# A change to a kernel

A Trainium2 kernel in raw Bass. Each change is traced through the code before it is run; then its result is given, and at the end why.

## The inputs

From the reference program:

~~~python
D_MODEL = 1024
BATCH = 1
SEQ = 256
DEPTH = 2
CHUNK = 64
N_A_LAYERS = DEPTH // 2
N_B_LAYERS = DEPTH - N_A_LAYERS
EPS = 1e-6
MA_HEADS = 8
MA_QK = 64
MA_V = D_MODEL // MA_HEADS
MA_CONV = 4
MA_QK_COLS = 2 * MA_HEADS * MA_QK
MA_PROJ = MA_QK_COLS + 2 * D_MODEL + 2 * MA_HEADS
SB_HEADS = 16
SB_DIM = D_MODEL // SB_HEADS
SB_BLOCK = 128
PEER_HEADS = 8
PEER_NKEYS = 128
PEER_EXPERTS = PEER_NKEYS * PEER_NKEYS
PEER_QDIM = 256
PEER_TOPK = 16
PEER_BLOCK = 128
N_EVEN = (DEPTH + 1) // 2
N_ODD = DEPTH // 2
DIFF_HEADS = 4
DIFF_QK_DIM = 64
DIFF_V_DIM = 2 * DIFF_QK_DIM
ATTN_Q_BLOCK = 128
MOBA_HEADS = 4
MOBA_HEAD_DIM = 128
MOBA_BLOCK = 256
MOBA_TOPK = 3
MOBA_Q_CHUNK = 64
DIFF_QK_W = DIFF_HEADS * 2 * DIFF_QK_DIM
DIFF_V_W = DIFF_HEADS * DIFF_V_DIM
MOBA_W = MOBA_HEADS * MOBA_HEAD_DIM
HY_IN_W = 2 * DIFF_QK_W + DIFF_V_W + 3 * MOBA_W
HY_MIX_W = DIFF_V_W + MOBA_W
GLA_HEADS = 4
GLA_K_W = D_MODEL // 2
GLA_V_W = D_MODEL
GLA_DK = GLA_K_W // GLA_HEADS
LN_EPS = 1e-5
def setup_inputs(seed=0):
    out = dict(first_inputs(seed))
    for name, value in second_inputs(seed + 1).items():
        if name != "x":
            out[name + "_2"] = value
    return out
def setup_inputs(seed=0):
    import zlib
    import numpy as np
    out = dict(_drawn_inputs(seed))
    spreads = {}
    factors = {'ada_b': 3.009,
     'norm_mix_g': 5.918,
     'norm_ffn_g': 4.028,
     'ma_hnorm_g': 7.322,
     'kv_ada_b': 8.0,
     'kv_norm_g': 7.892,
     'k_norm_g': 8.0,
     'sb_q_norm_g': 8.0,
     'diff_lambda_2': 2.998,
     'diff_subln_2': 30.19,
     'gla_b_gate_2': 8.0,
     'gla_norm_2': 26.594}
    for name, (base, spread) in spreads.items():
        noise = np.random.default_rng([zlib.crc32(name.encode()), seed]).standard_normal(out[name].shape)
        drawn = base * np.exp(spread * noise) if base else spread * noise
        out[name] = jnp.asarray(drawn.astype(out[name].dtype))
    for name, factor in factors.items():
        out[name] = (out[name] * factor).astype(out[name].dtype)
    return out
~~~

## The kernel

This version passes the check below. Parts that the changes do not touch are left out, as marked.

~~~python
import math
import numpy as np
import concourse.bass as bass
from concourse import mybir
from concourse.alu_op_type import AluOpType as ALU
from contextlib import ExitStack
D = 1024
T = 256
TB = T // 128
RING = 4
SPLITS = 4
EPS = 1e-6
# ... lines 13 to 27 left out
    BOUNDS.append((_pattern, len(KINDS), len(KINDS) + len(_pattern) * _n))
    for _kind in _pattern * _n:
        (POS if _kind == "s" else ADA_POS).append(len(KINDS))
        KINDS.append(_kind)
ADA_ROWS = len(ADA_POS) // 8
TAIL = 3
SPLIT_TURNS = (0, 1, 2, 4, 5, 6, 7, 8)
NORMS = {"mix0": (0, 0, 1), "ffn0": (1, 3, 4), "kv": (2, 8, 9), "mix1": (3, 6, 7), "ffn1": (4, 11, 12)}
LN_TURNS = {6: 0, 7: 1, 8: 2}
CHUNK_GROUPS = ((0, 1), (1, 2), (2, 4), (4, 6), (6, 8))
GROUPS = len(CHUNK_GROUPS)
OUT_GROUPS = [4 if n == 3 else GROUPS for n in range(9)]
SRC_PARTS = {0: 3, 1: 5, 2: 5, 4: 5}
GATE_ROW = (2, 5, 10, 13)
HEAD, BODY = 28, 24
STEP_AT = [j for j in range(52, 125) if (j - 52) % 8 != 7]
STEPS_BY = [sum(at <= j for at in STEP_AT) for j in range(128)]
FIRST_STEP = STEP_AT[0]
EARLY = 51
EXP_AT = 14
def slot(pos):
    return pos % RING
def full(pos):
    return 16 * (pos // RING + 1)
def stride(positions, first, step, times):
    d = positions[first + step] - positions[first]
    assert d % RING == 0 and all(positions[first + step * i] == positions[first] + d * i for i in range(times))
    return d
def build(nc, io, out):
    fp32 = mybir.dt.float32
    fp32r = mybir.dt.float32r
    u32 = mybir.dt.uint32
    fp16 = mybir.dt.float16
    ACT = mybir.ActivationFunctionType
    AX = mybir.AxisListType
    pe, act, dve, pool, sp = nc.tensor, nc.scalar, nc.vector, nc.gpsimd, nc.sync
    ctx = ExitStack()
    with ctx:
        def sem(name):
            return ctx.enter_context(nc.semaphore(name))
        def sbuf(name, shape, dtype=fp32):
            return ctx.enter_context(nc.sbuf_tensor(name, shape, dtype))
# ... lines 70 to 76 stand in the diff
        with nc.sbuf_tensor("step_places", [128, 2, 2, 4, 128], fp16) as step_places, nc.sbuf_tensor("pick_parts", [128, 64, 2, 4, 2], fp16) as pr_parts:
            pass
        hidden = sbuf("hidden_split", [128, 3, 2, T], fp32r)
        mods = sbuf("mods", [128, ADA_ROWS, 8])
# ... lines 81 to 92 stand in the diff
        normed_low = arena[:, 0:2 * D].rearrange("p (c t) -> p c t", t=T)
        normed_tok = arena[:, 3 * D:5 * D].rearrange("p (c t) -> p c t", t=T)
        HIGH, REST = 0, 1
        class Place:
            def __init__(self, start=COMMON, end=ROUTE + 768):
                self.at, self.end = start, end
            def __call__(self, *shape, parts=128):
                n = int(np.prod(shape))
                v = arena[0:parts, self.at:self.at + n]
                self.at += n
                assert self.at <= self.end, self.at
                if len(shape) == 2:
                    v = v.rearrange("p (a b) -> p a b", b=shape[1])
                elif len(shape) == 3:
                    v = v.rearrange("p (a b c) -> p a b c", b=shape[1], c=shape[2])
                elif len(shape) == 4:
                    v = v.rearrange("p (a b c d) -> p a b c d", b=shape[1], c=shape[2], d=shape[3])
                return v
        class Chain:
            def __init__(self, eng, name):
                self.eng, self.sem, self.n = eng, sem(name), 0
            def __call__(self, *instructions):
# ... lines 115 to 117 left out
                self.eng.wait_ge(self.sem, self.n)
        after_dve = Chain(dve, "dve_step_done")
# ... lines 120 to 122 left out
        consts_in = sem("consts_in")
# ... lines 124 to 154 left out
        activated_ready = sem("activated_ready")
        product_ready = sem("product_ready")
        halves_summed = sem("wide_halves_summed")
        halves_copied = sem("second_halves_copied")
# ... lines 159 to 172 left out
        def first_of(bank):
            return ps[:, bank, 0:T]
        def second_of(bank):
            return ps[:, bank, T:2 * T]
        def splits_until(eng, n):
            eng.wait_ge(split_ready, n)
        def high(n, i=0, step=1):
# ... lines 180 to 183 left out
            act.activation(wsplit[:, n % SPLITS, HIGH, :], ring[:, slot(POS[n]), :], ACT.Copy).then_inc(high_ready, 1)
# ... lines 185 to 187 left out
        def rest(eng, n, i=0, step=1):
            eng.wait_ge(high_ready, i * step + (n + 1))
            w = wsplit[:, n % SPLITS]
            eng.tensor_tensor(w[:, REST, :], ring[:, slot(POS[n]), :], w[:, HIGH, :].bitcast(fp32), ALU.subtract).then_inc(split_ready, 1)
# ... lines 192 to 196 left out
        def chunk_split(turn, c):
            for m, (first, _) in enumerate(CHUNK_GROUPS):
                if turn is not None and c == first:
# ... lines 200 to 215 left out
        def lin_rows(n0, bank, turn=None, tail=False, split=None, split0=0, between=None, bank_free=None, rows_of=lambda part, c: hTsplit[:, part, c, :]):
# ... lines 217 to 295 left out
        def gate_w_act(src):
            act.activation(gate_w(HIGH), src, ACT.Copy).then_inc(gate_w_high, 1)
# ... lines 298 to 340 left out
        def turn_act(n):
            for c0, c1 in CHUNK_GROUPS:
                act.wait_ge(turned, 4 * n + c0 // 2 + 1)
                act.activation(hTsplit[:, HIGH, c0:c1], turned_group(c0, c1), ACT.Copy).then_inc(turned_out, 1)
# ... lines 345 to 465 left out
        def ln_sum_dve(tb, columns, bank=0):
# ... lines 467 to 472 left out
        def ln_part_dve(tb, half, bank=0):
# ... lines 474 to 481 left out
        def layer_norm_dve(k, done_tiles, n0, bank=0):
# ... lines 483 to 578 left out
        def silu_row_act(bank):
            act.wait_ge(silu_spread, 1)
            act.activation(silu_row[:], ps[:, bank:bank + 2, :].rearrange("p a b -> p (a b)"), ACT.Copy).then_inc(silu_row_ready, 1)
# ... lines 582 to 594 left out
        def gate_down0_sp():
            sp.wait_ge(ada_used, 104)
            gate_in_sp(1, edge_b)
# ... lines 598 to 600 left out
        def gate_peer1_sp():
            sp.wait_ge(pr_built, 2 * STEPS)
            gate_in_sp(3, edge_b)
        def gate_spread_pe(k, bank):
            row = GATE_ROW[k]
            pe.wait_ge(mod_ready, row + 1)
            for c in range(8):
                mm = pe.matmul(ps[:, bank + c // 4, (c % 4) * 128:(c % 4 + 1) * 128], mods[:, row, c:c + 1].broadcast_to([128, 128]), ident[:],
                               start=True, stop=True)
            mm.then_inc(gate_spread, 1)
        def gate_act(k, bank, dst):
            act.wait_ge(gate_spread, 1)
            act.activation(dst, ps[:, bank:bank + 2, :].rearrange("p a b -> p (a b)"), ACT.Copy).then_inc(gate_ready, 1)
        PAIRS = 6
        def up_bank(j):
            return 2 + j if j < 2 else 4 + j % 3
        def up_tile(j):
            return j if j < 2 else 2 * j - 2
        def split_wait(n0, p, i):
            pe.wait_ge(split_ready, i * (2 * PAIRS) + (n0 + p + 1))
        halves_before = 42
        def dense_pe(n0, n, jbefore, turn_n):
            def up(j, p, i, wait, turn=None):
                split_wait(n0, p, i)
                if wait:
                    pe.wait_ge(activated_ready, i * PAIRS + (jbefore + j - 2))
                w = wsplit[:, (n0 + p) % SPLITS]
                for c in range(8):
                    chunk_split(turn, c)
                    if j == n - 1:
                        mm = passes(first_of(up_bank(j)), lambda part: w[:, part, c * 128:(c + 1) * 128], lambda part: hTsplit[:, part, c, :], c == 0, c == 7)
                    else:
                        mm = wide_passes(up_bank(j), lambda part: w[:, part, c * 128:(c + 1) * 128], hTsplit[:, :, c, :], c == 0, c == 7)
                mm.then_inc(tiles_used, 1)
            def down(j, p, i, start):
                split_wait(n0, p, i)
                pe.wait_ge(hidden_ready, i * PAIRS + (jbefore + j + 1))
                w = wsplit[:, (n0 + p) % SPLITS]
                for b in range(TB):
                    for half in range(2):
                        mm = passes(ps[:, 2 * b + half, :], lambda part: hidden[:, j % 3, part, b * 128:(b + 1) * 128],
# ... lines 642 to 649 left out
            def turn(i, first):
                for j in range(PAIRS):
                    up(j + 2, 2 + 2 * j, i, not first or j >= 1)
                    if first and j == 0:
                        pe.wait_ge(activated_ready, jbefore + 2)
                    down(j, 3 + 2 * j, i, first and j == 0)
# ... lines 656 to 664 left out
        def dense_act(n0, n, jbefore, pbefore):
            def split_high(p, i):
                high(n0 + p, i, 2 * PAIRS)
            def second_half(j, i, wait):
# ... lines 669 to 671 left out
                if j == n - 1:
                    act.activation(activated[:, j % 3, :], first_of(up_bank(j)), ACT.Relu).then_inc(halves_copied, 1)
                else:
                    act.activation(activated[:, j % 3, :], second_of(up_bank(j)), ACT.Copy).then_inc(halves_copied, 1)
            def hidden_top(j, i, wait):
# ... lines 677 to 679 left out
                act.activation(hidden[:, j % 3, HIGH, :], activated[:, j % 3, :], ACT.Copy).then_inc(hidden_high, 1)
# ... lines 681 to 701 left out
        def dense_dve(n0, n, jbefore, pbefore, beside):
            def split_rest(p, i):
                rest(dve, n0 + p, i, 2 * PAIRS)
            def summed(j, i):
                dve.wait_ge(halves_copied, i * PAIRS + (halves_before + pbefore + j + 1))
                a = activated[:, j % 3, :]
                dve.tensor_tensor(a, a, first_of(up_bank(j)), ALU.add).then_inc(activated_ready, 1)
# ... lines 709 to 716 left out
            def step(j, splits, i):
                summed(j, i)
# ... lines 719 to 735 left out
            dve.wait_ge(halves_copied, halves_before + pbefore + n)
# ... lines 737 to 739 left out
        acts_early = arena[:, 0:EARLY * T].rearrange("p (t j) -> p t j", j=EARLY)
        acts_late = arena[:, EARLY * T:ROUTE].rearrange("p (t j) -> p t j", j=128 - EARLY)
        activated = edge_a.rearrange("p (a t) -> p a t", a=3)
# ... lines 743 to 778 left out
        def mlstm_pool():
# ... lines 780 to 782 left out
            for dst, src in ((ml_wg, io["ml_wg"]), (ml_bif, io["ml_bif"]), (ml_conv_w, io["ml_conv_w"]), (ml_mask, io["ml_mask"]),
                             (ml_sel, io["ml_sel"]), (ml_pick, io["ml_pick"]), (ml_hnorm, io["ml_hnorm"])):
# ... lines 785 to 879 left out
        def mlstm_act():
# ... lines 881 to 883 left out
            act.activation(ml_gate_w(HIGH), ml_gate_src(), ACT.Copy).then_inc(gate_w_high, 1)
# ... lines 885 to 891 left out
            def tap(c):
                act.wait_ge(tiles_used, ML_T + c + 1)
                act.activation(ml_y[:, c % 2, :], ps[:, QK_BANK[c], 0:T], ACT.Copy, scale=ml_conv_w[:, c, 3:4]).then_inc(ml_tap, 1)
# ... lines 895 to 915 left out
            act.activation(ml_cols, ps[:, 6, 0:16].rearrange("p (a h) -> p a h", a=2), ACT.Copy).then_inc(ml_cols_ready, 1)
# ... lines 917 to 924 left out
            def out_high(h):
# ... lines 926 to 928 left out
                act.activation(mlstm_out(HIGH, h), ml_x[:, h % 2], ACT.Copy).then_inc(ml_xh, 1)
# ... lines 930 to 939 left out
            for tb in range(TB):
                act.activation(ml_v[:, tb], ps[:, 2 * tb:2 * tb + 2, :].rearrange("p a b -> p (a b)"), ACT.Copy).then_inc(ml_v_r, 1)
# ... lines 942 to 965 left out
        def mlstm_dve():
            dve.wait_ge(silu_c_ready, 1)
            for a in range(16):
# ... lines 969 to 977 left out
                elif a == 8:
# ... lines 979 to 981 left out
                elif a == 9:
# ... lines 983 to 1071 left out
                if h == 7:
                    two_out(0)
                rest(dve, ML_T + 18 + h)
                gated(h)
                if h == 5:
                    rstd(0)
            variance(1)
            rest(dve, ML_O + 2)
            two_out(2)
            rstd(1)
            rest(dve, ML_O + 3)
            rest(dve, ML_O + 4)
            two_out(4)
            rest(dve, ML_O + 5)
            two_out(6)
            rest(dve, ML_O + 6)
            scale_dve("ffn0")
# ... lines 1089 to 1095 stand in the diff
        BLOCKS = ((0, 2, 16, 0), (2, 2, 8, 32), (4, 12, 4, 48))
        assert all(any(a0 <= a < a0 + na and b < nb for a0, na, nb, _ in BLOCKS) for a in range(16) for b in range(16) if (a + 1) * (b + 1) <= 16)
        PAIRS_KEPT = 96
        pr_cand, pr_c2 = pr(TB, 8, PAIRS_KEPT), pr(TB, PAIRS_KEPT)
        pr_g, pr_e = pr(TB, 8, 16), pr(TB, 8, 16)
        pr_pos, pr_half = pr(TB, 8, 16).bitcast(u32), pr(2, TB * 128).bitcast(u32)
        pr_halff = ps[:, 0, :].rearrange("p (n a c) -> p n a c", n=2, a=TB)
        pr_eq = pr(2, TB * 128, 16)
        pr_block, pr_mix = pr(3, TB * 128), pr(2, TB * 128)
        pr_shift, pr_mask = pr(TB * 128).bitcast(u32), pr(TB * 128).bitcast(u32)
        pr_sel = pr(2, TB, 128)
        pr_sum = pr(2, TB * 8)
        pr_iota = edge_a[:, 0:64].bitcast(fp16)
        pr_places = edge_a[:, 64:64 + 2 * T].bitcast(fp16).rearrange("p (q n a d) -> p q n a d", n=2, a=4, d=2)
# ... lines 1110 to 1116 stand in the diff
             "onehots_ready", "weighted_onehots_ready", "routing_built", "done_tiles_weighted",
             "routing_kept", "tile_weighted"))
        def step_weights(q):
            return ps[:, q % 3, :].rearrange("p (a j) -> p a j", a=STEP)
        def with_step(j):
            return STEP_AT.index(j) if j in STEP_AT else None
# ... lines 1123 to 1129 stand in the diff
            if not isinstance(i, int):
                return acts_late[:, :, bass.ds(i * BODY + (j - EARLY), 1)].rearrange("p t a -> p (t a)")
            return acts_early[:, :, j] if j < EARLY else acts_late[:, :, j - EARLY]
# ... lines 1133 to 1139 stand in the diff
            tq, tu, td = FIRST[f"peer{l}q"], FIRST[f"up{l}"], FIRST[f"down{l}"]
            turn_pe(turn)
            def score(s):
                pe.wait_ge(pr_q_out, 16 * l + s + 1)
                if s >= 2:
                    pe.wait_ge(pr_s_out, 16 * l + s - 1)
                for tb in range(TB):
                    mm = pe.matmul(ps[:, 2 + s % 2, tb * 128:(tb + 1) * 128], pr_q[:, s % 2, tb * 128:(tb + 1) * 128],
                                   pr_sk[:, s % 2, :], start=True, stop=True)
                mm.then_inc(pr_scored, 1)
            first_two_cols(tq, ps[:, 0, 0:T], ps[:, 1, 0:T], turn)
            pe.wait_ge(pr_par, 32 * (l + 1))
            score(0)
            for s in range(2, 16):
                pe.wait_ge(pr_q_out, 16 * l + s - 1)
                lin_cols(tq + s, ps[:, s % 2, 0:T])
                score(s - 1)
            def up(j):
                if j >= 3:
                    pe.wait_ge(activated_ready, 128 * l + j - 2)
                if j - 3 >= FIRST_STEP:
                    pe.wait_ge(pr_weighted, weighted_count(l, j - 3))
                if wide(j):
# ... lines 1163 to 1169 left out
            def routing(q):
# ... lines 1171 to 1175 left out
                for a in range(STEP):
                    for part in range(2):
                        mm = pe.matmul(ps[:, q % 3, 128 * a:128 * a + 128], step_places[:, q % 2, 0, a, :], step_weights_in[:, q % 2, part, a, :],
# ... lines 1179 to 1223 left out
        def peer_act(l, turn, norm, scaled):
            tq, tu, td = FIRST[f"peer{l}q"], FIRST[f"up{l}"], FIRST[f"down{l}"]
            rms_act(2 * l + 1, tq)
            modulated_turn_act(turn, norm, scaled)
            high(tq + 2)
            def scores_out(s):
                act.wait_ge(pr_scored, 16 * l + s + 1)
                if s >= 2:
                    act.wait_ge(pr_topped, 16 * l + s - 1)
                act.activation(pr_s[:, s % 2], ps[:, 2 + s % 2, 0:T].rearrange("p (a n) -> p a n", a=2), ACT.Copy).then_inc(pr_s_out, 1)
            for s in range(16):
                act.wait_ge(tiles_used, tq + s + 1)
                if s >= 2:
                    act.wait_ge(pr_scored, 16 * l + s - 1)
                act.activation(pr_q[:, s % 2, :], ps[:, s % 2, 0:T], ACT.Copy).then_inc(pr_q_out, 1)
                high(tq + s + 3)
                if s:
# ... lines 1241 to 1247 stand in the diff
                    act.activation(acts(j), acts(j), ACT.Gelu).then_inc(activated_ready, 1)
                    return
                kept, bank = STEP * STEPS_BY[j], ps[:, 4 + j % 3]
                if kept:
                    step = act.activation(bank[:, 0:kept], bank[:, 0:kept], ACT.Gelu)
                if kept < T:
                    step = act.activation(acts(j)[:, kept:T], bank[:, kept:T], ACT.Gelu)
                step.then_inc(activated_ready, 1)
                high(tu + j + 3)
            def hidden_top(j, i=0):
                if not (isinstance(i, int) and j < 3):
                    act.wait_ge(tiles_used, i * BODY + (td + j - 2))
                act.activation(hidden[:, j % 3, HIGH, :], acts(j, i), ACT.Copy).then_inc(hidden_high, 1)
            def hidden_first(j):
                act.wait_ge(pr_routed, STEPS * (l + 1))
                act.wait_ge(pr_built, STEPS * (l + 1))
                hidden_top(j)
            def keep(q):
                act.wait_ge(pr_routed, STEPS * l + q + 1)
                act.activation(acts_late[:, STEP * q:STEP * q + STEP, STEP_AT[q] - EARLY:], step_weights(q)[:, :, STEP_AT[q]:], ACT.Copy).then_inc(pr_kept, 1)
# ... lines 1268 to 1270 left out
            for j in range(128):
# ... lines 1272 to 1280 left out
                if j == HEAD + 3:
                    act.wait_ge(pr_cols_t, l + 1)
                    for n in range(2):
                        src = ps[:, 2, T * n:T * n + T].rearrange("p (q a) -> p q a", a=STEP).unsqueeze(3).broadcast_to([128, STEPS, STEP, 2])
                        act.activation(pr_places[:, :, n], src, ACT.Copy).then_inc(pr_cols_out, 1)
# ... lines 1286 to 1295 left out
                        hidden_top(3 + k, i)
            for j in range(3 + 5 * BODY, 128):
                high(td + j)
                hidden_top(j)
        def peer_dve(l, turn):
            tq, tu, td = FIRST[f"peer{l}q"], FIRST[f"up{l}"], FIRST[f"down{l}"]
            norm_turn_dve(turn, normed_low)
            rests_dve(tq)
            dve.wait_ge(pr_par, 32 * (l + 1))
            def both(f):
                after_dve(*[f(tb) for tb in range(TB)])
            def top16(src, spare, val, idx):
                both(lambda tb: dve.max(val(tb)[:, 0:8], src(tb)))
                both(lambda tb: dve.max_index(idx(tb)[:, 0:8], val(tb)[:, 0:8], src(tb)))
                both(lambda tb: dve.match_replace(spare(tb), val(tb)[:, 0:8], src(tb), -3.0e38))
                both(lambda tb: dve.max(val(tb)[:, 8:16], spare(tb)))
                both(lambda tb: dve.max_index(idx(tb)[:, 8:16], val(tb)[:, 8:16], spare(tb)))
            for s in range(16):
# ... lines 1314 to 1320 stand in the diff
                    last = dve.tensor_tensor(pr_cand[:, tb, :, at:at + na * nb].rearrange("p h (a b) -> p h a b", b=nb),
                                             v[:, :, 0, a0:a0 + na].unsqueeze(3).broadcast_to([128, 8, na, nb]),
                                             v[:, :, 1, 0:nb].unsqueeze(2).broadcast_to([128, 8, na, nb]), ALU.add)
            after_dve(last)
            for h in range(8):
                top16(lambda tb: pr_cand[:, tb, h], lambda tb: pr_c2[:, tb], lambda tb: pr_g[:, tb, h], lambda tb: pr_pos[:, tb, h])
            g = pr_g.rearrange("p a h k -> p (a h) k")
            e = pr_e.rearrange("p a h k -> p (a h) k")
            dve.tensor_tensor(e, g, g[:, :, 0].unsqueeze(2).broadcast_to([128, 16, 16]), ALU.subtract).then_inc(pr_exp_in, 1)
            flat = pr_pos.rearrange("p a h k -> p (a h k)")
            m1, m2, place = pr_block[:, 0], pr_block[:, 1], pr_block[:, 2]
            after_dve(dve.tensor_copy(place, flat))
            after_dve(dve.tensor_scalar(m1, place, float(BLOCKS[1][3]), None, ALU.is_ge), dve.tensor_scalar(m2, place, float(BLOCKS[2][3]), None, ALU.is_ge))
            after_dve(dve.tensor_tensor(pr_mix[:, 0], m1, m2, ALU.add),
                      dve.scalar_tensor_tensor(out=pr_mix[:, 1], in0=m1, scalar=2.0, in1=m2, op0=ALU.mult, op1=ALU.add))
            after_dve(dve.tensor_scalar(pr_shift, pr_mix[:, 0], -1.0, 4.0, ALU.mult, ALU.add),
                      dve.tensor_scalar(pr_mask, pr_mix[:, 1], -4.0, 15.0, ALU.mult, ALU.add))
            after_dve(dve.tensor_tensor(pr_half[:, 0], flat, pr_shift, ALU.logical_shift_right),
                      dve.tensor_tensor(pr_half[:, 1], flat, pr_mask, ALU.bitwise_and))
            after_dve(dve.tensor_copy(pr_halff, pr_half.rearrange("p n (a c) -> p n a c", a=2)))
            first = pr_halff[:, 0].rearrange("p a c -> p (a c)")
            after_dve(dve.scalar_tensor_tensor(out=first, in0=m1, scalar=-2.0, in1=first, op0=ALU.mult, op1=ALU.add))
            after_dve(dve.scalar_tensor_tensor(out=first, in0=m2, scalar=-6.0, in1=first, op0=ALU.mult, op1=ALU.add))
            for n in range(2):
                idx = pr_idxf.rearrange("p t (h a) k -> p t h a k", a=2)[:, :, :, n, :]
                at = pr_halff[:, n].rearrange("p t (h k) -> p t h k", h=8)
                for a in range(16):
                    last = dve.scalar_tensor_tensor(out=pr_eq[:, n, :, a].rearrange("p (t h k) -> p t h k", t=TB, h=8), in0=at, scalar=float(a),
                                                    in1=idx[:, :, :, a].unsqueeze(3).broadcast_to([128, TB, 8, 16]), op0=ALU.is_equal, op1=ALU.mult)
                after_dve(last)
                after_dve(dve.tensor_reduce(pr_sel[:, n].rearrange("p a c -> p (a c)"), pr_eq[:, n], AX.X, ALU.add))
            dve.wait_ge(pr_exp, l + 1)
            after_dve(dve.tensor_reduce(pr_sum[:, 0], e, AX.X, ALU.add))
            after_dve(dve.reciprocal(pr_sum[:, 1], pr_sum[:, 0]))
            dve.tensor_tensor(g, e, pr_sum[:, 1].unsqueeze(2).broadcast_to([128, 16, 16]), ALU.mult).then_inc(pr_chosen, 1)
            def up_rest(j):
                rest(dve, tu + j)
                if HEAD <= j < HEAD + 16 and (j - HEAD) % 2:
# ... lines 1359 to 1365 stand in the diff
                dve.wait_ge(activated_ready, 128 * l + STEP_AT[q])
                early, late = acts_early[:, tokens, :], acts_late[:, tokens, 0:STEP_AT[q] - EARLY]
                dve.tensor_tensor(early, early, g[:, :, 0:EARLY], ALU.mult)
                dve.tensor_tensor(late, late, g[:, :, EARLY:STEP_AT[q]], ALU.mult).then_inc(pr_routed, 1)
            def weigh_tile(j):
                n = STEP * STEPS_BY[j]
                dve.wait_ge(activated_ready, 128 * l + j + 1)
                dve.wait_ge(pr_kept, STEPS * l + STEPS_BY[j])
                place = acts(j)[:, 0:n]
                dve.tensor_tensor(place, place, ps[:, 4 + j % 3, 0:n], ALU.mult).then_inc(pr_weighted, 1)
# ... lines 1376 to 1382 stand in the diff
            def pairs(v):
                return v.unsqueeze(2).broadcast_to([128, STEP, 64, 2])
            def onehots(q):
                if q >= 2:
                    dve.wait_ge(pr_built, STEPS * l + q - 1)
                two_iotas = pr_iota.rearrange("p (j d) -> p j d", d=2).unsqueeze(1).broadcast_to([128, 2 * STEP, 64, 2])
                dve.tensor_tensor(step_places[:, q % 2].rearrange("p n a (j d) -> p (n a) j d", d=2), two_iotas,
                                  pr_places[:, q].rearrange("p n a d -> p (n a) d").unsqueeze(2).broadcast_to([128, 2 * STEP, 64, 2]),
                                  ALU.is_equal).then_inc(pr_places_r, 1)
            def weighted_onehots(q):
                dve.wait_ge(pr_places_r, STEPS * l + q + 1)
                step = dve.tensor_tensor(step_weights_in[:, q % 2].rearrange("p k a (j d) -> p k a j d", d=2),
                                         step_places[:, q % 2, 1].rearrange("p a (j d) -> p a j d", d=2).unsqueeze(1).broadcast_to([128, 2, STEP, 64, 2]),
                                         pr_parts[:, q].unsqueeze(3).broadcast_to([128, 2, STEP, 64, 2]), ALU.mult)
                step.then_inc(pr_parts_r, 1)
            def down_rest(j, i=0):
                if not (isinstance(i, int) and j < 3):
                    rest(dve, td + j, i, BODY)
                else:
                    dve.wait_ge(pr_routed, STEPS * (l + 1))
                dve.wait_ge(hidden_high, i * BODY + (128 * l + j + 1))
                dve.tensor_tensor(hidden[:, j % 3, REST, :], acts(j, i), hidden[:, j % 3, HIGH, :].bitcast(fp32), ALU.subtract).then_inc(hidden_ready, 1)
                if l == 0 and j % 2 == 1 and j < 112:
                    ada_dve(48 + j // 2, edge_b)
            splits_until(dve, tu + HEAD)
            up_rest(HEAD)
            up_rest(HEAD + 1)
            for j in range(HEAD, 129):
                if j + 1 in STEP_AT:
# ... lines 1412 to 1417 stand in the diff
                    weighted_onehots(with_step(j + 1))
                if j >= 127:
# ... lines 1420 to 1426 stand in the diff
            down_rest(2)
            dve.wait_ge(pr_weighted, weighted_count(l, 127))
            looped = 3 * l
            for j in range(3, 3 + (5 - looped) * BODY):
                down_rest(j)
            if looped:
                with dve.Fori(5 - looped, 5) as i:
                    for k in range(BODY):
                        down_rest(3 + k, i)
            for j in range(3 + 5 * BODY, 128):
                down_rest(j)
            if l == 0:
                for later in ("kv", "mix1", "ffn1"):
                    scale_dve(later)
            residual_dve(2 * l + 1, 3 if l else 1, edge_b, td + 128, HY_T if l else SB_T, None if l else 2, scale=1.0 / PICK_SCALE)
        SB_TURNED = 6
        sb = Place()
# ... lines 1444 to 1451 left out
        assert sb.at + 16 * T <= ROUTE
# ... lines 1453 to 1462 left out
        def sb_params_pool():
            pool.wait_ge(src_ready, src_done(2))
            for dst, src in ((sb_pairs, io["sb_pairs"]), (sb_mask, io["sb_mask"]), (sb_g, io["sb_gains"])):
# ... lines 1466 to 1468 left out
        def sb_pe():
# ... lines 1470 to 1483 left out
            for c in range(8):
# ... lines 1485 to 1489 left out
                elif c >= 2:
# ... lines 1491 to 1496 left out
            for c in range(8):
# ... lines 1498 to 1504 left out
                elif c == 2:
# ... lines 1506 to 1539 left out
            def beside_v(c):
                if c == 0:
                    q_sums(7)
                elif c == 1:
                    z(0)
                    z(1)
                elif 3 <= c <= 6:
# ... lines 1547 to 1562 left out
        def sb_act():
# ... lines 1564 to 1583 left out
            for c in range(8):
                act.wait_ge(tiles_used, SB_T + c + 1)
                square(c, c % 2)
                act.activation(sb_kT[:, c, :], ps[:, c % 2, 0:T], ACT.Copy).then_inc(sb_raw, 1)
# ... lines 1588 to 1595 left out
                elif c == 1:
# ... lines 1597 to 1601 left out
                elif c == 2:
# ... lines 1603 to 1605 left out
            for c in range(8):
                act.wait_ge(tiles_used, FIRST["sb_q"] + c + 1)
                square(8 + c, c % 2)
                act.activation(sb_qT[:, c, :], ps[:, c % 2, 0:T], ACT.Copy).then_inc(sb_q_r, 1)
# ... lines 1610 to 1620 left out
            def turned_out_(h):
# ... lines 1622 to 1624 left out
                act.activation(sb_aT[:, h % SB_TURNED], ps[:, h % 2, 0:384], ACT.Copy).then_inc(sb_t_r, 1)
            def out_high(c):
                act.wait_ge(sb_pv, 2 * c + 2)
                act.activation(hTsplit[:, HIGH, c, :], ps[:, 4 + c % 2, 0:T], ACT.Copy).then_inc(sb_oh, 1)
# ... lines 1629 to 1644 left out
            for odd in range(2):
                step = act.activation(sb_v[:, 0, :, odd, 64 * odd:64 * odd + 64], v_rows(0, odd), ACT.Copy)
# ... lines 1647 to 1743 left out
        def hy_params_pool():
            pool.wait_ge(x_ready, 4)
            for dst, src in ((hy_rope, io["hy_rope"]), (hy_swap, io["hy_swap"]), (hy_mask, io["hy_mask"]), (hy_subln, io["diff_subln"]),
                             (hy_lam.rearrange("p a b -> p (a b)"), io["diff_lambda"].partition_broadcast(128))):
                pool.dma_start(dst, src).then_inc(hy_par, 16)
        def hy_pe():
# ... lines 1750 to 1762 left out
            def scores(u):
# ... lines 1764 to 1767 left out
                elif u >= 2:
# ... lines 1769 to 1783 left out
            def values(u):
# ... lines 1785 to 1788 left out
                elif u in (2, 4):
                    pe.wait_ge(ml_out, 8 + u // 2)
                elif u >= 5:
# ... lines 1792 to 1804 left out
            def spread(j):
# ... lines 1806 to 1809 left out
                elif j == 2:
# ... lines 1811 to 1840 left out
            def beside_out(c):
# ... lines 1842 to 1845 left out
                elif c == 1:
                    turn(6)
                elif c == 2:
# ... lines 1849 to 1852 left out
                elif c == 3:
# ... lines 1854 to 1856 left out
                elif c == 4:
# ... lines 1858 to 1861 left out
        def hy_act():
# ... lines 1863 to 1867 left out
            def channels(u, a):
# ... lines 1869 to 1871 left out
                act.activation(hy_x[:, u % 2, a], ps[:, channel_bank(u, a), 0:T], ACT.Copy).then_inc(hy_raw, 1)
# ... lines 1873 to 1885 left out
            def turned_w(u):
# ... lines 1887 to 1889 left out
                act.activation(hy_wT[:, u % 2], ps[:, 3, 0:384], ACT.Copy).then_inc(hy_t_r, 1)
            def outs(u):
# ... lines 1892 to 1894 left out
                if kind == "d":
                    act.activation(hy_o[:, h], o, ACT.Copy)
# ... lines 1897 to 1899 left out
            def out_high(u, src):
                if OUT_AT[u] == 3:
                    act.wait_ge(tiles_used, HY_O)
                act.activation(mlstm_out(HIGH, OUT_AT[u]), src, ACT.Copy).then_inc(ml_xh, 1)
# ... lines 1904 to 1914 left out
            for tb in range(TB):
                act.activation(hy_v[:, tb], ps[:, 2 * tb:2 * tb + 2, :].rearrange("p a b -> p (a b)"), ACT.Copy).then_inc(hy_vr, 1)
# ... lines 1917 to 1945 left out
        def hy_dve():
# ... lines 1947 to 1957 left out
            def rotated(u):
# ... lines 1959 to 1961 left out
                first = dve.tensor_tensor(hy_t[:, 0], hy_x[:, u % 2], cos, ALU.mult)
                dve.wait_ge(hy_rot, u + 1)
                after_dve(first, dve.tensor_tensor(hy_t[:, 1], ps[:, 6, :].rearrange("p (a t) -> p a t", a=2), sin, ALU.mult))
# ... lines 1965 to 2036 left out
            for u in range(3, 8):
# ... lines 2038 to 2047 left out
                elif u == 7:
# ... lines 2049 to 2072 left out
        def ln_pool(k, dst):
# ... lines 2074 to 2077 left out
            for r, name in enumerate(("ln_mix_g", "ln_mix_b") if k % 2 == 0 else ("ln_ffn_g", "ln_ffn_b")):
                pool.dma_start(dst[:, r, :], io[name][k // 2, :].partition_broadcast(128)).then_inc(rows_in, 16)
# ... lines 2080 to 2098 left out
        gl = Place(2 * D, EDGE)
# ... lines 2100 to 2131 left out
        def gla_pool():
            pool.memset(gl_one, 1.0).then_inc(gl_zeroed, 1)
            for dst, src in ((gl_wl, io["gla_low"]), (gl_wu, io["gla_up"]), (gl_bg, io["gla_bg"]), (gl_mask, io["gla_mask"]),
                             (gl_norm, io["gla_norm"])):
                pool.dma_start(dst, src).then_inc(gl_par, 16)
        def gla_pe():
# ... lines 2138 to 2233 left out
            def beside_out(c):
                if c == 0:
                    sums(2)
                elif c == 1:
                    values(3)
                    spread(2)
                elif c == 2:
                    sums(3)
                elif c == 3:
# ... lines 2243 to 2247 left out
        def gla_act():
            act.wait_ge(gl_low_d, 1)
            act.activation(gl_low, ps[0:16, 3, 0:T], ACT.Copy).then_inc(gl_low_r, 1)
# ... lines 2251 to 2256 left out
            def decay(lvl):
                act.wait_ge(gl_dec, lvl + 1)
                if lvl < GLA_LEVELS - 1:
                    first = gla_halves(lvl, gl_kd[:, lvl])[0]
                    act.activation(first, first, ACT.Exp, scale=1.0 / 16)
                second = gla_halves(lvl, gl_qd[:, lvl])[1]
                act.activation(second, second, ACT.Exp, scale=1.0 / 16).then_inc(gl_e, 1)
            def col_out(c):
# ... lines 2265 to 2267 left out
                elif c % 2 == 0:
# ... lines 2269 to 2271 left out
                act.activation(dst, ps[:, 4 + c % 2, 0:T], ACT.Copy, scale=scale).then_inc(gl_cols, 1)
# ... lines 2273 to 2278 left out
            for tb in range(TB):
                act.activation(gl_v[:, tb], ps[:, 2 * tb:2 * tb + 2, :].rearrange("p a b -> p (a b)"), ACT.Copy).then_inc(gl_vr, 1)
# ... lines 2281 to 2290 left out
            def off(h):
# ... lines 2292 to 2294 left out
                act.activation(gl_p[:, h % 2, 1], ps[:, 4, 0:128], ACT.Copy).then_inc(gl_off, 1)
# ... lines 2296 to 2301 left out
            def out_high(h):
                act.wait_ge(ml_x_r, 12 + h + 1)
                for c in (2 * h, 2 * h + 1):
                    if c == 3:
                        act.wait_ge(tiles_used, GL_O)
                    act.activation(mlstm_out(HIGH, c), gl_r[:, c], ACT.Copy).then_inc(ml_xh, 1)
# ... lines 2308 to 2333 left out
        def gla_dve():
# ... lines 2335 to 2418 left out
            def summed(h):
                if h == 3:
                    dve.wait_ge(gl_half_masked, 1)
                if h >= 2:
                    dve.wait_ge(gl_pv, h - 1)
                dve.wait_ge(gl_masked, h + 1)
                after_dve(dve.tensor_tensor(gl_m[:, 0:1024], gl_m[:, 0:1024], gl_m[:, 1024:2048], ALU.add))
                after_dve(dve.tensor_tensor(gl_m[:, 0:512], gl_m[:, 0:512], gl_m[:, 512:1024], ALU.add))
                blocks = gl_p[:, h % 2].rearrange("p (a b) t -> p a b t", b=2)[:, :, 0, :]
                two = gl_m[:, 0:512].rearrange("p (l b t) -> p l b t", l=2, b=2)
                dve.tensor_tensor(blocks, two[:, 0], two[:, 1], ALU.add).then_inc(gl_p_r, 1)
# ... lines 2430 to 2454 left out
            summed(0)
            masked(1)
            summed(1)
# ... lines 2458 to 2461 left out
            summed(2)
# ... lines 2463 to 2474 left out
            summed(3)
# ... lines 2476 to 2492 left out
        def _(eng):
            eng.dma_start(x[:], io["x"]).then_inc(x_in, 16)
            eng.dma_start(c_col, io["c"]).then_inc(c_in, 16)
            for s in range(RING):
                eng.dma_start(ring[:, s, :], io["stream"][s]).then_inc(tile_full[s], 16)
            def refill(pos, i, s_step, a_step, step):
                if KINDS[pos] == "s":
                    eng.wait_ge(split_ready, i * s_step + (POS.index(pos) + 1))
                else:
                    eng.wait_ge(ada_used, i * a_step + (ADA_POS.index(pos) + 1))
                src = io["stream"][pos + RING] if isinstance(i, int) else \
                    io["stream"][bass.ds(i * step + (pos + RING), 1), :, :].rearrange("a p n -> p (a n)")
                eng.dma_start(ring[:, slot(pos), :], src).then_inc(tile_full[slot(pos)], 16)
            beside = {"up0_late": lambda: gate_row_out_sp(1), "down0_late": gate_down0_sp, "sb": lambda: gate_row_out_sp(2), "sb_v": gate_sb_sp,
                      "up1_late": lambda: gate_row_out_sp(3), "down1_end": gate_peer1_sp}
            for (name, _, _), (pattern, lo, hi) in zip(SEGMENTS, BOUNDS):
# ... lines 2509 to 2512 left out
                times = (hi - lo) // period
                s_step, a_step = (pattern.count(kind) * period // len(pattern) for kind in "sa")
                with eng.Fori(0, times) as i:
                    for pos in range(lo, lo + period):
                        refill(pos, i, s_step, a_step, period)
                for pos in range(lo + times * period, hi):
                    refill(pos, 0, s_step, a_step, period)
            by_rows = out.rearrange("b (a p) n -> p (b a) n", p=128)
            eng.wait_ge(x_half, 5)
            eng.dma_start(by_rows[:, 0], x[:, 0]).then_inc(out_done, 16)
            for half in range(2):
                eng.wait_ge(x_ready, 8 + half)
                eng.dma_start(by_rows[:, 1, 512 * half:512 * half + 512], x[:, 1, 512 * half:512 * half + 512]).then_inc(out_done, 16)
            eng.wait_ge(out_done, 16 * 3)
        @block.gpsimd
        def _(eng):
            eng.memset(ones_col, 1.0).then_inc(ones_set, 1)
# ... lines 2530 to 2536 stand in the diff
            mlstm_pool()
            peer_pool(0)
            sb_params_pool()
            rests_pool(SB_T + 3, 21)
            rests_pool(FIRST["sb_out"], 3)
            peer_pool(1)
            hy_params_pool()
            ln_pool(0, rows)
            ln_pool(1, rows)
            gla_zero_pool()
            gla_pool()
            ln_pool(2, rows)
# ... lines 2549 to 2555 stand in the diff
            peer_pe(1, 4)
            hy_pe()
            mlp_pe(0, 6)
            gla_pe()
            mlp_pe(1, 8)
        @block.scalar
        def _(eng):
# ... lines 2563 to 2569 stand in the diff
            peer_act(1, 4, "ffn1", 5)
            hy_act()
            mlp_act(0, 6)
            gla_act()
# ... lines 2574 to 2580 stand in the diff
            sb_dve()
            peer_dve(1, 4)
            hy_dve()
            mlp_dve(0, 6)
            gla_dve()
            mlp_dve(1, 8)
def row_tiles(w):
    n = w.shape[1] // D
    return w.reshape(8, 128, n, D).transpose(2, 0, 1, 3).reshape(-1, 128, D)
def col_tiles(w):
    n = w.shape[1] // 128
    return w.reshape(8, 128, n, 128).transpose(2, 1, 0, 3).reshape(-1, 128, D)
def dense_tiles(up, down):
    n = up.shape[0]
    tiles = np.empty((2 * n, 128, D), up.dtype)
    tiles[0:2] = up[0:2]
    tiles[2:2 * n - 2:2] = up[2:]
    tiles[3:2 * n - 2:2] = down[:n - 2]
# ... lines 2599 to 2604 left out
def constants():
# ... lines 2606 to 2608 left out
    c = {"ident": np.eye(128, dtype=f), "iota": np.broadcast_to(n.astype(f), (128, 128)).copy(), "ones": np.ones((128, 128), f)}
# ... lines 2610 to 2636 left out
def lay_out(a):
# ... lines 2638 to 2660 left out
    io = {
# ... lines 2662 to 2678 left out
    return {k: np.ascontiguousarray(v) for k, v in io.items()} | constants()
def kernel(**inputs):
# ... lines 2681 to 2684 left out
    io = {k: nc.dram_tensor("in_" + k, v.shape, mybir.dt.float32, kind="ExternalInput").ap() for k, v in arrays.items()}
    out = nc.dram_tensor("out", (1, T, D), mybir.dt.float32, kind="ExternalOutput").ap()
    build(nc, io, out)
    r = run_bass_kernel_spmd(nc, [{"in_" + k: v for k, v in arrays.items()}], core_ids=[0])
    return r.results[0]["out"]
~~~

## The check

Each version is built for the chip and then run in the instruction-level simulator with its race detector on. The run must end, and the outputs must be finite and agree with the reference within bounds. A version can fail by a data race, a semaphore race, a deadlock, NaN or inf, wrong values, a read of memory that it has not written, or a refusal by the build. The simulator fills memory that was never written with NaN and refuses most reads of bytes that still belong to an earlier tile. The race detector takes semaphore waits and drains, with what follows from them, as order. Queue order serves between TensorE's matmuls and transposes, except in the row-tile case below; on another engine it does not order a compute instruction's write after an earlier compute instruction's read, whatever the distance. It also counts as data races, when nothing orders them, two engines on one PSUM bank and 32-partition quadrant, reads included; two matmuls from different row tiles of one tiling mode into one bank and quadrant; and two Pool instructions in which different Q7 cores both read or both write the same 16 partitions, the cores being counted from each operand's start partition. A wait on an engine's compute instruction covers its earlier compute instructions. Most reads of SBUF or PSUM bytes last written under another tensor's name are refused, padding included.

## Change 1, to the kernel above

~~~diff
--- before.py
+++ after.py
@@ -70,7 +70,6 @@
         ring = sbuf("weight_ring", [128, RING, D])
         x = sbuf("x", [128, TB, D])
         ident = sbuf("ident", [128, 128])
-        iota = sbuf("iota", [128, 128])
         stat = sbuf("stat", [128, 256])
         wsplit = sbuf("weight_split", [128, SPLITS, 2, D], fp32r)
         hTsplit = sbuf("hT_split", [128, 2, 8, T], fp32r)
@@ -81,12 +80,12 @@
         gains = sbuf("gains", [128, len(NORMS), 8])
         silu_row = sbuf("silu_c_row", [128, D])
         ln_cols = sbuf("ln_columns", [128, 2 * len(LN_TURNS), 8])
-        ROUTE, EDGE = T * 128, T * 128 + 768 + D
+        ROUTE, EDGE = T * 128, T * 128 + 768 + D + 64
         with nc.sbuf_tensor("below_q_input", [128, ROUTE - 16 * T], fp32), nc.sbuf_tensor("q_input_split", [128, 2, 8, T], fp32r) as q_input:
             pass
         arena = sbuf("arena", [128, EDGE])
         ps = ctx.enter_context(nc.psum_tensor("ps", [128, 8, 512], fp32))
-        edge_a, edge_b = arena[:, ROUTE:ROUTE + 768], arena[:, ROUTE + 768:EDGE]
+        edge_a, edge_b = arena[:, ROUTE:ROUTE + 768], arena[:, ROUTE + 768:ROUTE + 768 + D]
         rows = arena[:, 0:3 * D].rearrange("p (r n) -> p r n", r=3)
         tok = arena[:, 3 * D:5 * D].rearrange("p (a n) -> p a n", a=TB)
         COMMON = 5 * D
@@ -1089,7 +1088,7 @@
             rest(dve, ML_O + 7)
             residual_dve(0, 0, ml_gate, ML_O + 8, FIRST["peer0q"], 1, bank=4)
         pr = Place(start=EARLY * T, end=ROUTE)
-        pr_sk, pr_iota16 = pr(2, 128), pr(16)
+        pr_sk, pr_iota32 = pr(2, 128), pr(128)
         pr_q, pr_s, pr_s2 = pr(2, T), pr(2, TB, 128), pr(TB, 128)
         pr_val, pr_idxf = pr(TB, 16, 16), pr(TB, 16, 16)
         pr_idx = pr(TB, 16, 16).bitcast(u32)
@@ -1110,7 +1109,8 @@
         STEP = 4
         STEPS = T // STEP
         assert len(STEP_AT) == STEPS and EARLY < FIRST_STEP
-        step_weights_in = edge_b.bitcast(fp16).rearrange("p (r k a j) -> p r k a j", r=2, k=2, a=STEP)
+        second_halves = arena[:, ROUTE + 64 + 2 * T:ROUTE + 64 + 3 * T]
+        step_weights_in = arena[:, ROUTE + 64 + 3 * T:EDGE].bitcast(fp16).rearrange("p (r k a j) -> p r k a j", r=2, k=2, a=STEP)
         (pr_par, pr_q_out, pr_scored, pr_s_out, pr_topped, pr_chosen, pr_exp_in, pr_exp, pr_cols_t, pr_cols_out,
          pr_places_r, pr_parts_r, pr_built, pr_routed, pr_kept, pr_weighted) = (sem("peer_" + s) for s in (
              "params_in", "q_out", "scored", "scores_out", "topped", "chosen", "exp_in_ready", "exp_ready", "cols_turned", "cols_out",
@@ -1123,7 +1123,7 @@
         def weighted_count(l, j):
             return (128 - FIRST_STEP) * l + j - FIRST_STEP + 1
         def wide(j):
-            return 30 <= j < 51
+            return 30 <= j < 51 or 52 <= j < 92 and j % 2 == 0
         def wide_count(l, j):
             return sum(wide(m) for m in range(128)) * l + sum(wide(m) for m in range(j + 1))
         def acts(j, i=0):
@@ -1133,7 +1133,7 @@
         def peer_pool(l):
             pool.wait_ge(src_ready, src_done(4 if l else 1))
             pool.dma_start(pr_sk, io["sub_keys"][l]).then_inc(pr_par, 16)
-            pool.dma_start(pr_iota16, io["iota"][:, 0:16]).then_inc(pr_par, 16)
+            pool.dma_start(pr_iota32, io["iota"]).then_inc(pr_par, 16)
             rests_pool(FIRST[f"peer{l}q"] + 3, 13)
             rests_pool(FIRST[f"up{l}"], HEAD)
         def peer_pe(l, turn):
@@ -1241,7 +1241,10 @@
                     scores_out(s - 1)
             def activate(j):
                 act.wait_ge(tiles_used, tu + j + 1)
-                if wide(j):
+                if wide(j) and j >= FIRST_STEP:
+                    act.activation(second_halves, second_of(4 + j % 3), ACT.Copy).then_inc(halves_copied, 1)
+                    act.wait_ge(halves_summed, wide_count(l, j))
+                elif wide(j):
                     act.activation(acts(j), second_of(4 + j % 3), ACT.Copy).then_inc(halves_copied, 1)
                     high(tu + j + 3)
                     act.wait_ge(halves_summed, wide_count(l, j))
@@ -1314,7 +1317,7 @@
                 dve.wait_ge(pr_s_out, 16 * l + s + 1)
                 top16(lambda tb: pr_s[:, s % 2, tb], lambda tb: pr_s2[:, tb], lambda tb: pr_val[:, tb, s], lambda tb: pr_idx[:, tb, s])
                 dve.memset(stat[:, 253:254], 0.0).then_inc(pr_topped, 1)
-            after_dve(dve.tensor_copy(pr_idxf, pr_idx))
+            after_dve(dve.tensor_copy(pr_iota, pr_iota32), dve.tensor_copy(pr_idxf, pr_idx))
             for tb in range(TB):
                 v = pr_val[:, tb].rearrange("p (h a) k -> p h a k", a=2)
                 for a0, na, nb, at in BLOCKS:
@@ -1359,7 +1362,11 @@
                     ada_dve((104 if l else 40) + (j - HEAD) // 2, edge_b)
             def summed(j):
                 dve.wait_ge(halves_copied, wide_count(l, j))
-                dve.tensor_tensor(acts(j), acts(j), first_of(4 + j % 3), ALU.add).then_inc(halves_summed, 1)
+                first = first_of(4 + j % 3)
+                if j >= FIRST_STEP:
+                    dve.tensor_tensor(first, second_halves, first, ALU.add).then_inc(halves_summed, 1)
+                else:
+                    dve.tensor_tensor(acts(j), acts(j), first, ALU.add).then_inc(halves_summed, 1)
             def weigh(q):
                 g, tokens = step_weights(q), slice(STEP * q, STEP * q + STEP)
                 dve.wait_ge(pr_built, STEPS * l + q + 1)
@@ -1376,7 +1383,6 @@
             def weight_parts():
                 dve.wait_ge(pr_cols_t, l + 1)
                 whole = ps[:, 3, 0:T].rearrange("p (q a) -> p q a", a=STEP).unsqueeze(3).broadcast_to([128, STEPS, STEP, 2])
-                dve.tensor_copy(pr_iota, iota[:])
                 after_dve(dve.tensor_scalar(pr_parts[:, :, 0], whole, PICK_SCALE, None, ALU.mult))
                 after_dve(dve.scalar_tensor_tensor(out=pr_parts[:, :, 1], in0=whole, scalar=PICK_SCALE, in1=pr_parts[:, :, 0], op0=ALU.mult, op1=ALU.subtract))
                 dve.wait_ge(pr_cols_out, 2 * (l + 1))
@@ -1412,6 +1418,8 @@
                     if with_step(j + 1) == 0:
                         weight_parts()
                     onehots(with_step(j + 1))
+                if j - 1 >= FIRST_STEP and wide(j - 1):
+                    summed(j - 1)
                 if j - 1 in STEP_AT:
                     weigh(with_step(j - 1))
                 if j + 1 in STEP_AT:
@@ -1420,7 +1428,7 @@
                     down_rest(j - 127)
                 if j + 2 < 131:
                     up_rest(j + 2)
-                if j < 128 and wide(j):
+                if j < FIRST_STEP and wide(j):
                     summed(j)
                 if j - 1 >= FIRST_STEP:
                     weigh_tile(j - 1)
@@ -2530,7 +2538,6 @@
             eng.memset(rms_eps, EPS).then_inc(ones_set, 1)
             eng.memset(ln_eps, LN_EPS).then_inc(ones_set, 1)
             eng.dma_start(ident[:], io["ident"]).then_inc(consts_in, 16)
-            eng.dma_start(iota[:], io["iota"]).then_inc(consts_in, 16)
             eng.dma_start(mods[:], io["mods"]).then_inc(mods_in, 16)
             eng.dma_start(gains[:], io["gains"]).then_inc(mods_in, 16)
             eng.dma_start(ln_cols[:], io["ln_columns"]).then_inc(mods_in, 16)
@@ -2549,7 +2556,7 @@
             ln_pool(3, rows)
         @block.tensor
         def _(eng):
-            eng.wait_ge(consts_in, 32)
+            eng.wait_ge(consts_in, 16)
             mlstm_pe()
             peer_pe(0, 1)
             sb_pe()
@@ -2563,7 +2570,7 @@
             eng.wait_ge(c_in, 16)
             eng.activation(silu_c, c_col, ACT.Silu).then_inc(silu_c_ready, 1)
             eng.wait_ge(x_in, 16)
-            eng.wait_ge(consts_in, 32)
+            eng.wait_ge(consts_in, 16)
             mlstm_act()
             peer_act(0, 1, "ffn0", 2)
             sb_act()
@@ -2574,7 +2581,7 @@
             mlp_act(1, 8)
         @block.vector
         def _(eng):
-            eng.wait_ge(consts_in, 32)
+            eng.wait_ge(consts_in, 16)
             eng.wait_ge(x_in, 16)
             mlstm_dve()
             peer_dve(0, 1)
~~~

### Trace

**Step 1. The hunks.**
- The `iota` tensor (512 B per partition) goes.
- `EDGE` grows by 64 floats. `edge_b` keeps its start `ROUTE + 768` and its length D.
- `pr_iota16` (16 floats) becomes `pr_iota32` (128 floats) in `pr`.
- New `second_halves` covers `ROUTE+576..ROUTE+832`. `step_weights_in` moves to `ROUTE+832..ROUTE+1856`.
- `wide(j)` also covers even j in 52..90.
- `peer_pool` loads the whole iota into `pr_iota32`.
- `activate` gains a branch for late wide tiles. It uses `halves_copied` and `halves_summed`.
- `pr_iota` is filled right after the top-16 loop and no longer in `weight_parts`.
- `summed` writes back to PSUM banks 4..6 for late tiles.
- `summed(j - 1)` is issued for late tiles, and the old call is limited to j < 52.
- One `consts_in` DMA goes, and three waits drop from 32 to 16.

**Step 2. `consts_in` and the iota path.** The only remaining `consts_in` increment in the printed Pool code is the ident load, 16, and each changed wait asks for 16. Is `iota` read anywhere else? Its printed reader, `dve.tensor_copy(pr_iota, iota[:])`, is removed. `pr_iota32` is `[128,128]` fp32, and `edge_a[:, 0:64].bitcast(fp16)` is `[128,128]`, so the copy's shapes agree. `dve.wait_ge(pr_par, 32 * (l + 1))` still matches two DMAs of 16 per layer and stands before the copy. `after_dve` orders the copy before `onehots`.

**Step 3. Space.** Does `pr` still fit? It starts at 13056. The pieces sum to 1664 (through `pr_s2`), 3200 (through `pr_idx`), 4928 (with candidates), 6208 (through `pr_half`), 14400 (with `pr_eq`), 15680 (through `pr_mix`), and 16736 with the rest. The end is 29792, below `ROUTE` = 32768. The tail lies over the q input, as it partly did before. `pr_mix` is written by DVE only after all sixteen scores, which follow the q projections. The arena grows 256 B while `iota` gives back 512 B.

**Step 4. The edge layout.** `pr_places` ends at `ROUTE+64+512`, exactly where `second_halves` starts. That buffer has 256 floats and ends where `step_weights_in` starts. The latter has 1024 floats, which is 2048 fp16 = 2·2·4·128. `second_halves` covers the first 64 columns of `edge_b`. `ada_dve(..., edge_b)` in `up_rest` last runs at j = 43, and ACT first writes `second_halves` at j = 52, after `tiles_used` of a tile whose split DVE made later. At the end, `gate_peer1_sp` waits `pr_built` 128. That needs DVE's last weighted one-hots, issued after `summed(90)`, so the load into `edge_b` comes after the last read of `second_halves`.

**Step 5. A late wide tile, j = 52.** ACT copies the second half of bank 4 + 52 % 3 = 5 and increments `halves_copied`. DVE in iteration 53 waits for it, adds `second_halves` and `first` into `first`, and increments `halves_summed`. ACT waits `wide_count(l, 52)` = 41·l + 22, and then runs Gelu. The operands are one PSUM input, one SBUF input and an fp32 PSUM output, which the Trainium skill's PSUM page allows. The two engines take turns on bank 5. `up(55)` reuses the bank only after `activated_ready` and `pr_weighted` for tile 52. `high(tu + j + 3)` is issued once, at the end of `activate`. For j = 54, ACT overwrites `second_halves` only after it has waited for `halves_summed` of 52.

**Step 6. Can ACT and DVE block each other here?** `activate(j)` now waits for DVE iteration j + 1. `weigh_tile(j-1)` in iteration j needs `keep` of the step at j - 1. If ACT issues `keep` for j - 1 after `activate(j-1)` and before `activate(j)`, then `summed(j-1)`, `weigh`, `keep`, `weigh_tile` follow in turn. The placement of `keep` in ACT's loop is in left-out lines 1272 to 1280, so this is not decided. The position of `summed(j - 1)` ahead of `weigh` fits that order.

**Step 7. Who else counts `halves_copied`?** The old `wide` covered 30..50, which is 21 tiles per layer and 42 over two layers. The new set adds 52, 54, …, 90, which is 20 tiles, so 41 per layer and 82 over two. `wide_count` follows this by itself. But the same semaphore serves the dense layers: `dense_act` does `.then_inc(halves_copied, 1)`, and the waits in `dense_dve` use the printed constant `halves_before = 42`. No hunk alters that line.

**Step 8. The dense waits by hand.** `summed(j, i)` waits `halves_copied >= i * PAIRS + (42 + pbefore + j + 1)`. In the first dense layer, taking `pbefore` = 0, trip j = 0 waits 43, and j = 5 waits 48. The count is 82 once both peer layers end, and semaphores only rise there. DVE had itself seen `wide_count(1, 90)` = 82 in its last peer `summed`. The correct threshold for j = 0 would be 83. Forty dense tiles in, i·6 + `pbefore` + j + 43 reaches 83, where the wait would still accept a copy forty tiles too early.

**Step 9. What the passing wait was protecting.** In the old code it ordered DVE after ACT's `act.activation(activated[:, j % 3, :], second_of(up_bank(j)), ACT.Copy)`, and through ACT after PE's `up(j)`. Now `dve.tensor_tensor(a, a, first_of(up_bank(j)), ALU.add)` can read `activated[:, 0, :]` and bank 2 with neither ordered before it. Does another wait in `summed` close it? Its printed body has only this one. The split waits in `rest` that DVE has passed before this `summed` concern `high_ready` of weight copies that ACT issues ahead of the second-half copy of this tile, so they do not cover it. DVE's read and write of `activated` therefore have no order against ACT's write. Its access to bank 2 has no order against PE's matmuls, nor against ACT's read of the other half of the same bank. The PSUM page counts any two engines on one bank and quadrant as a collision, reads included.

**Step 10. Kind of failure.** The wait is met long beforehand by increments with a fixed order, so it is an early pass and not a choice between increments. No cycle comes from it: an early DVE raises `activated_ready` early and releases others. Wrong sums would follow, but the detector meets the unordered accesses first.

**Step 11. Weighing.** The new peer path closes on its printed waits, except for `keep`'s hidden position, which gives a small chance of an earlier hang. The stale 42 against 82 holds on every schedule, from the first dense `summed` on. The forecast is a data race on `activated` and the up banks in the first dense layer.

Verdict before the run: it fails with a data race (chance of passing: 4 in 100).

### Result

The version failed with a data race.

~~~text
PsumBankConflict: PSUM bank conflict (core 0): DVE READ(ps) and the earlier PE WRITE(ps) both use PSUM bank 2, partitions 0-31, and nothing orders them: the earlier instruction is PE instruction #12793 and engine DVE is only synchronized with PE instructions through #12768.
Prior Instruction I-16268 :  PE Matmult out=[dt.float32@ps_set+1024:[[4096, 128], [1, 256]]] in=[dt.float32r@hT_split_set+1280:[[4096, 128], [1, 256]], dt.float32r@weight_split_set+1664:[[8192, 128], [1, 128]]] start_tensor_calc=False stop_tensor_calc=False tile_size=(128, 128) tile_position=(0, 0) 
Current Instruction I-29300 : DVE TensorTensor wait:S[second_halves_copied]>=43 out=[dt.float32@arena_set+32768:[[34624, 128], [1, 256]]] in=[dt.float32@arena_set+32768:[[34624, 128], [1, 256]], dt.float32@ps_set+1024:[[4096, 128], [1, 256]]] op=AluOpType.add  update:S[activated_ready]++1
~~~

## Trying a fix

Steps 7 to 9 found this. The message's `second_halves_copied` wait for 43 is `halves_before` 42 plus 1; PSUM offset 1024 is bank 2, arena offset 32768 is `activated[:, 0, :]`. DVE is ordered only through PE #12768, not #12793. The base must be 2 · 41 = 82.

~~~diff
--- before.py
+++ after.py
@@ -618,5 +618,5 @@
         def split_wait(n0, p, i):
             pe.wait_ge(split_ready, i * (2 * PAIRS) + (n0 + p + 1))
-        halves_before = 42
+        halves_before = 82
         def dense_pe(n0, n, jbefore, turn_n):
             def up(j, p, i, wait, turn=None):
~~~

With 82 the first dense wait asks for 83, which only ACT's copy of dense tile 0 supplies, and the final wait in `dense_dve` moves with it. The two peer layers give exactly 21 + 20 increments each, so no wait asks for too many. The stop came in the first dense layer, so both peer layers had run. What remains is a hidden use of the old count in left-out lines, or a later clash; both look unlikely. Chance of passing: 93 in 100.

The patched version passed the check.

The pass confirms that 82 restores the order, and that no later clash or left-out use of the old count stops the check, the risk the forecast named. The patch cures the fault, adds no order beyond what the kernel had before, and gives up no part of the change. The 82 is still a literal that the next edit of `wide` can make stale; deriving it from the predicate would mend that. The patched version was not run on a chip.

## Why change 1 failed

The rule is the check's own: two engines on one PSUM bank and quadrant need an order between them, and a wait for at least a count gives no order after a later increment when earlier increments alone can meet it. DVE's last peer `summed` had already waited for `wide_count(1, 90)` = 82. In the passing kernel the first dense wait was met only by the first dense copy, which put DVE after ACT's copy and so after PE's matmuls for up tile 0.

A chip could be harmed likewise, since nothing there makes DVE wait for the dense copy. The Trainium skill's PSUM page says overlapping accesses of two engines to one bank and quadrant are not arbitrated, raise an error and mostly return wrong data; an early add also uses a stale `activated`. Not run.

The trace in hindsight. Steps 7 and 8 decided it, and they hold. Step 9 named bank 2 and PE's matmuls, the reported pair; its race on `activated` against ACT is not in the message. The pass of the patched version, with the same peer path, settles step 6's doubt about `keep` and the "small chance of an earlier hang" in step 11, and closes the space and layout questions for the simulator. Step 6 rested on left-out lines, as did step 2's search for other readers of `iota` and, in step 8, "taking `pbefore` = 0", which the message's wait fits.

To carry over. When a change alters how often earlier code increments a semaphore that later code shares, recompute every constant base in the later waits; here a literal 42 stood for twice the number of wide tiles.
